# A change to a kernel

A Trainium2 kernel in Tile. Each change is traced through the code before it is run; then its result is given, and at the end why.

## The inputs

From the reference program:

~~~python
D_MODEL = 1024
BATCH = 1
SEQ = 256
DEPTH = 2
MIX_W = D_MODEL // 4
N_BRANCH = 4
CHUNK = 64
EPS = 1e-6
ROPE_BASE = 10000.0
CONV_K = 4
RET_HEADS = 4
RET_DK = MIX_W // RET_HEADS
RET_DV = MIX_W // RET_HEADS
SSD_HEADS = 4
SSD_P = MIX_W // SSD_HEADS
SSD_N = 128
SSD_GROUPS = 2
SSD_CONV_CH = MIX_W + 2 * SSD_GROUPS * SSD_N
GLA_HEADS = 4
GLA_DK = MIX_W // (2 * GLA_HEADS)
GLA_DV = MIX_W // GLA_HEADS
GLA_RANK = 16
GLA_TAU = 16.0
ML_HEADS = 4
ML_DK = MIX_W // ML_HEADS
ML_DV = MIX_W // ML_HEADS
D_FF = 2816
N_EXPERTS = 8
TOP_K = 2
EXPERT_FF = 2816
IN_SIZES = (
    MIX_W, MIX_W, MIX_W, MIX_W,
    MIX_W, SSD_CONV_CH, SSD_HEADS,
    GLA_HEADS * GLA_DK, GLA_HEADS * GLA_DK, MIX_W, MIX_W, GLA_RANK,
    2 * MIX_W, MIX_W, MIX_W, ML_HEADS, ML_HEADS,
    N_BRANCH * D_MODEL,
)
IN_COLS = sum(IN_SIZES)
MIX_WIDTH = D_MODEL
ATTN_WIDTH = MIX_WIDTH // 2
POOL_WIDTH = MIX_WIDTH - ATTN_WIDTH
HEAD_DIM = 64
N_HEADS = ATTN_WIDTH // HEAD_DIM
N_KV_HEADS = 2
def setup_inputs(seed=0):
    out = dict(first_inputs(seed))
    for name, value in second_inputs(seed + 1).items():
        if name != "x":
            out[name + "_2"] = value
    return out
def setup_inputs(seed=0):
    import zlib
    import numpy as np
    out = dict(_drawn_inputs(seed))
    spreads = {}
    factors = {'ret_norm_g': 7.205,
     'ssd_conv_b': 3.326,
     'ssd_norm_g': 4.197,
     'gla_b_alpha': 3.688,
     'gla_norm_g': 4.197,
     'ml_conv_b': 4.495,
     'ml_b_i': 64.0,
     'ml_norm_g': 8.0,
     'ffn_norm_g': 2.792,
     'b_in_2': 4.612,
     'g_pre_mix_2': 3.868,
     'g_post_mix_2': 4.072,
     'g_pre_ffn_2': 3.47,
     'g_post_ffn_2': 4.366}
    for name, (base, spread) in spreads.items():
        noise = np.random.default_rng([zlib.crc32(name.encode()), seed]).standard_normal(out[name].shape)
        drawn = base * np.exp(spread * noise) if base else spread * noise
        out[name] = jnp.asarray(drawn.astype(out[name].dtype))
    for name, factor in factors.items():
        out[name] = (out[name] * factor).astype(out[name].dtype)
    return out
~~~

## The kernel

This version passes the check below. Parts that the changes do not touch are left out, as marked.

~~~python
import math
import numpy as np
import concourse.bass as bass
import concourse.tile as tile
from concourse import mybir
F32 = mybir.dt.float32
F32R = mybir.dt.float32r
I32 = mybir.dt.int32
U32 = mybir.dt.uint32
AF = mybir.ActivationFunctionType
ALU = mybir.AluOpType
PSUM = bass.MemoryType.PSUM
AX = mybir.AxisListType
P = 128
T = 256
D = 1024
KD = D // P
FF = 2816
NF = FF // P
NE = 8
CAP = 128
EPS = 1e-6
NEG = -1.0e30
_SIZES = [("rq", 256), ("rk", 256), ("rv", 256), ("rg", 256), ("sz", 256), ("sx", 256), ("sb", 256), ("sc", 256),
          ("sdt", 4), ("gq", 128), ("gk", 128), ("gv", 256), ("gr", 256), ("ga", 16), ("mqkq", 256), ("mqkk", 256),
          ("mv", 256), ("mo", 256), ("mi", 4), ("mf", 4), ("gate", 4096)]
_OFF = {}
# ... lines 28 to 31 left out
WIN_ORDER = ["mqkq", "mqkk", "sx", "sb", "sc", "sz", "gr", "rg", "small|gq", "gk", "gv", "mv", "rq", "rk", "rv", "mo"]
SD_ROW, SI_ROW, SF_ROW, GA_ROW = 0, 32, 64, 96
class Layout:
    def __init__(self):
        self.at, self.n = {}, 0
    def add(self, name, n):
        self.at[name] = (self.n, n)
        self.n += n
def par_layout():
    p = Layout()
    for l in range(2):
        for n, w in (("mixg", 8), ("ffng", 8), ("sconvw", 24), ("sconvb", 6), ("mconvw", 16), ("mconvb", 4), ("retg", 2),
                     ("ssdg", 2), ("glag", 2), ("mlg", 2), ("glab", 1), ("ssdd", 2), ("sbias", 1), ("alog", 1), ("walpha", 128)):
            p.add(f"{n}{l}", w)
    p.add("fing", 8)
    p.add("adab", 96)
    p.add("router", 64)
    return p
def par2_layout():
    p = Layout()
    for l in range(2):
        for n, w in (("bin", 10), ("gprem", 8), ("gpostm", 8), ("gpref", 8), ("gpostf", 8),
                     ("pscale", 4), ("sinks", 8)):
            p.add(f"{n}2{l}", w)
    return p
def cst_layout():
    c = Layout()
    for n, w in (("bones", 128), ("perm", 128), ("cos", 256), ("sin", 256), ("cmask", 128),
                 ("lmask", 448), ("hm", 4), ("sgn", 1), ("fmask", 1)):
        c.add(n, w)
    return c
def cst2_layout():
    c = Layout()
    for n, w in (("perm2", 128), ("wmask", 384), ("rc", 64), ("inv", 1), ("invs", 1), ("triu", 128), ("iota", 256),
                 ("before", 64)):
        c.add(n, w)
    return c
PAR, PAR2, CST, CST2 = par_layout(), par2_layout(), cst_layout(), cst2_layout()
LEVELS = (64, 32, 16, 8, 4, 2, 1)
def constants():
    c = np.zeros((P, CST.n), np.float32)
    def put(name, a, arr=c, lay=CST):
        o, n = lay.at[name]
        arr[:, o:o + n] = np.asarray(a, np.float64).reshape(P, n).astype(np.float32)
# ... lines 76 to 128 left out
def host_arrays(i):
    i = {k: np.asarray(v) for k, v in i.items()}
    out = {}
    def cols(v):
        v = np.ascontiguousarray(v).reshape(-1, P)
        return v.T
    par, par2 = (np.zeros((P, q.n), np.float32) for q in (PAR, PAR2))
    def put(name, a, rows=slice(0, P)):
        arr, lay = (par, PAR) if name in PAR.at else (par2, PAR2)
        o, n = lay.at[name]
        arr[rows, o:o + n] = np.asarray(a).reshape(-1, n)
# ... lines 140 to 172 left out
    def kcols(w, width=256):
        return w.reshape(KD, P, -1, width).transpose(2, 1, 0, 3).reshape(-1, P, KD * width)
    def krows(w, nk=2):
        return w.reshape(-1, nk, P, D).transpose(0, 2, 1, 3).reshape(-1, P, nk * D)
    for l in range(2):
        w = i["w_in"][l]
        def c(n):
            return w[:, _OFF[n][0]:_OFF[n][0] + _OFF[n][1]]
# ... lines 181 to 189 left out
        w2 = i["w_in_2"][l]
# ... lines 191 to 199 left out
    def mcols(w):
        a = w[:, :, :2560].reshape(NE, 2, 4, P, 5, 512).transpose(0, 4, 1, 3, 2, 5).reshape(NE, 10, P, 2048)
        b = w[:, :, 2560:].reshape(NE, 8, P, 256).transpose(0, 2, 1, 3).reshape(NE, 1, P, 2048)
        return np.concatenate([a, b], 1).reshape(NE * 11, P, 2048)
# ... lines 204 to 206 left out
class Prog:
    def __init__(self, tc, a, out, stop=None):
        self.tc, self.nc, self.a, self.out, self.stop = tc, tc.nc, a, out, stop
        self.n = 0
        self.set, self.loaded, self.tabled, self.holds = None, None, [], []
    def tile(self, pool, shape, tag, dt=F32, bufs=None):
        self.n += 1
        return pool.tile(list(shape), dt, tag=tag, name=f"{tag}_{self.n}", bufs=bufs)
    def w(self, shape, tag, dt=F32, bufs=2):
        return self.tile(self.work, shape, tag, dt, bufs)
    def par(self, name, j=0, n=1, rows=slice(0, P)):
        lay, t = (PAR, self.par_t) if name in PAR.at else (PAR2, self.par2_t)
        o = lay.at[name][0] + j
        return t[rows, o:o + n]
    def cst(self, name):
        o, n = CST.at[name]
        return self.cst_t[:, o:o + n]
    def cst2(self, name):
        o, n = CST2.at[name]
        return self.cst2_t[:, o:o + n]
    def after(self, later, earlier):
        self.tc.add_manual_dep(later.ins, earlier.ins.name,
                               mybir.DependencyInfo(mybir.DependencyClass.NoSync, mybir.DependencyReason.DATA),
                               reason="activation tables in order")
    SETS = {"nle": "natural_log_exp_and_others", "silu": "silu_and_others", "sig": "sigmoid_and_others"}
    def group(self, name):
        if self.set == name:
            return
        self.set = name
        p = self.nc.scalar.preload_act_table_set(self.SETS[name])
        for i in self.tabled:
            self.after(p, i)
        if self.loaded is not None and not self.tabled:
            self.after(p, self.loaded)
        self.loaded, self.tabled = p, []
    def act(self, out, in_, func, **kw):
        i = self.nc.scalar.activation(out, in_, func, **kw)
        if func not in (AF.Copy, AF.Identity, AF.Square, AF.Abs):
            self.after(i, self.loaded)
            self.tabled.append(i)
        return i
    def wait(self, *ins, late=False):
        if late:
            for i in ins:
# ... lines 251 to 262 left out
    def in_order(self):
        return self.tc.manual_schedule(engines={self.nc.vector.engine, self.nc.scalar.engine})
    def stt(self, out, a, s, b, op0, op1):
        return self.nc.vector.scalar_tensor_tensor(out, a, s, b, op0, op1)
    def mul(self, out, a, b):
        return self.nc.vector.tensor_tensor(out, a, b, ALU.mult)
    def add(self, out, a, b):
        return self.nc.vector.tensor_tensor(out, a, b, ALU.add)
    def sub(self, out, a, b):
        return self.nc.vector.tensor_tensor(out, a, b, ALU.subtract)
    def split(self, hi, lo, src):
        return self.nc.scalar.copy(hi, src), self.sub(lo, src, hi.bitcast(F32))
    def mm3(self, out, lh, ll, rh, rl, start, stop):
        m = self.nc.tensor.matmul
        i = m(out, lh, rh, start=start, stop=False, skip_group_check=True)
        m(out, lh, rl, start=False, stop=False, skip_group_check=True)
        m(out, ll, rh, start=False, stop=stop, skip_group_check=True)
        return i
    def ps(self, tag):
        return self.tile(self.psum, [P, 512], tag, bufs=self.banks[tag])
    def slot(self, tag, n, dt=F32, where=None):
        base, more = self.BASE[tag], self.more.get(tag, 0)
        if where is None:
            i = self.turn.get(tag, 0)
            self.turn[tag] = (i + 1) % (base + more)
            where = "base" if i < base else "more"
        if where == "base":
            return self.tile(self.ring, [P, n], tag, dt, base)
        return self.w([P, n], tag + "x", dt, more)
    def chunk(self, src, n=2048, where=None, cuts=1, spare=None):
        raw = self.slot("raw", 2048, where=where)
        for j in range(0, n, n // cuts):
# ... lines 295 to 309 left out
    def ahead(self, cuts=1):
        self.first = [self.chunk(q, where="base", cuts=cuts) for q in self.next]
    def kmajor(self, halves, width):
        out = []
        for hi, lo in halves:
            h, l = (t.rearrange("p (k c) -> p k c", c=width) for t in (hi, lo))
            out += [(h[:, k], l[:, k]) for k in range(hi.shape[-1] // width)]
        return out
    def wmode(self, ps, ws, xh, xl, ncol=2, start=True, stop=True):
        for k, (wh, wl) in enumerate(ws):
            for c in range(ncol):
                cs = slice(c * P, (c + 1) * P)
                self.mm3(ps[:, c * T:(c + 1) * T], wh[:, cs], wl[:, cs], xh[:, k], xl[:, k],
                         start and k == 0 and c == 0, stop and k == len(ws) - 1)
    def tmode(self, ps, ws, xh, xl):
        for k, (wh, wl) in enumerate(ws):
            for b in range(2):
                ts = slice(b * P, (b + 1) * P)
                self.mm3(ps[:, b * T:(b + 1) * T], xh[:, k, ts], xl[:, k, ts], wh, wl, k == 0 and b == 0, k == len(ws) - 1)
    def small(self, shape, tag, bufs=2):
        return self.tile(self.pers, shape, tag, F32, bufs)
    def square_sums(self, n, scale=None, tag="mm", add=None):
        s = self.small([P, 512], "sqs")
        ps = self.ps(tag)
# ... lines 334 to 349 left out
    def rsqrt(self, ms, scale, eps=None):
        r = self.w([P, 512], "t2", bufs=self.TB) if ms.shape[-1] == 512 else self.small([P, T], "rstd")
        self.act(r, ms, AF.Ln, scale=scale, bias=self.eps)
        self.act(r, r, AF.Exp, scale=-0.5)
        return r
    def pair(self, dp):
        return self.x[:, 2 * dp:2 * dp + 2].rearrange("p k t -> p (k t)")
    def half(self, banks, k):
        return banks[k // 2][:, k % 2 * T:k % 2 * T + T]
    def begin(self, g, shift=None, fin=None, alias=False):
        nc = self.nc
        W = T if shift is None else T + 2
# ... lines 362 to 403 left out
            def final():
                for k in range(KD):
                    self.stt(self.x[:, k], self.x[:, k], fin(k), r1, ALU.mult, ALU.mult)
            return r, out, final
        return r, out
    def places(self, tags, W):
        if W == T:
            ps = self.ps(tags[0])
            return [ps[:, c * T:c * T + T] for c in range(2)]
        return [self.ps(t)[:, :W] for t in tags]
    def raw_step(self, out, ws, k):
        g, shift, hi, lo = self.un
        wh, wl = ws[k]
        dp, j = divmod(k, 2)
        return [self.mm3(out[c], wh[:, c * P:c * P + P], wl[:, c * P:c * P + P], hi[dp][:, j], lo[dp][:, j],
                         k == 0 and (c == 0 or shift is not None), k == KD - 1) for c in range(2)]
    def raw(self, chunk, *tags):
        out = self.places(tags, T if self.un[1] is None else T + 2)
        ws = self.kmajor(chunk, 256)
        for k in range(KD):
            self.raw_step(out, ws, k)
        return out
    def settle(self, r, urgent=None):
        g, shift = self.un[:2]
        hh = self.tile(self.pers, [P, KD, T], "hh", F32R, 1)
        hl = self.tile(self.pers, [P, KD, T], "hl", F32R, 1)
        hs = []
        def scaled(dp):
            hs.append(self.small([P, 2, T], "xg", 3))
            for j in range(2):
                k = 2 * dp + j
                self.stt(hs[dp][:, j], self.x[:, k], g(k), r, ALU.mult, ALU.mult)
# ... lines 436 to 451 left out
    def rstd_of(self, pieces, scale):
        ps = self.ps("sm")
        for n, x in enumerate(pieces):
            sq = self.small([P, 2, T], "xg", 3).rearrange("p k t -> p (k t)")
            self.act(sq[:, :T], x, AF.Square)
            self.nc.tensor.matmul(ps[:, :T], self.ones, sq[:, :T], start=n == 0, stop=n == len(pieces) - 1)
        return self.rsqrt(ps[:, :T], scale)
    def conv(self, ps, wname, bname, j0, pad, r=None):
# ... lines 460 to 474 left out
    def scores(self, h, k, q, ps):
        r, t = slice(64 * (h % 2), 64 * (h % 2) + 64), h // 2
        m = self.nc.tensor.matmul
        m(ps[:, 0:256], k[r, t, 0:128], q[r, t, :], start=True, stop=True)
        m(ps[:, 256:384], k[r, t, 128:256], q[r, t, 128:256], start=True, stop=True)
    def values(self, po, h, v, s, tile=None, vs=None):
        t, r = (h // 2, slice(64 * (h % 2), 64 * (h % 2) + 64)) if tile is None else tile
        vs = slice(64 * h, 64 * h + 64) if vs is None else vs
        m = self.nc.tensor.matmul
        m(po[r, t * T:(t + 1) * T], v[:, 0, vs], s[:, 0:256], start=t == 0, stop=False, skip_group_check=True)
        m(po[r, t * T + 128:(t + 1) * T], v[:, 1, vs], s[:, 256:384], start=False, stop=True, skip_group_check=True)
    def row(self, src, r, ps):
        self.nc.tensor.matmul(ps, self.ident[:, r:r + 1].to_broadcast([P, P]), src, start=True, stop=True)
    def seg(self, rows, r, colT, h):
        ps = self.ps("sm")
        self.row(rows, r + h, ps[:, :T])
        e = self.w([P, 384], "seg", bufs=2)
        c = self.w([P, 2, P], "segd", bufs=2)
        for b in range(2):
            self.stt(c[:, b], ps[:, b * P:(b + 1) * P], colT[:, b, r + h:r + h + 1], self.cst("cmask"), ALU.add, ALU.min)
        self.act(e.rearrange("p (b i) -> p b i", b=3)[:, 0::2], c, AF.Exp)
        self.act(e[:, 128:256], ps[:, 128:256], AF.Exp, bias=colT[:, 2, r + h:r + h + 1])
        return e
    def headnorm(self, o, g, gate, extra=None):
        nc = self.nc
        sq = self.w([P, 512], "t2", bufs=self.TB)
        self.act(sq, o, AF.Square)
        ps = self.ps("sm")
# ... lines 503 to 518 left out
    def ysplit(self, y):
        yh = self.w([P, 2, T], "yh", F32R, bufs=2)
        yl = self.w([P, 2, T], "yl", F32R, bufs=2)
        self.split(yh.rearrange("p c t -> p (c t)"), yl.rearrange("p c t -> p (c t)"), y)
        return yh, yl
    def gla(self, sm, gq, gk, l):
        nc = self.nc
        ps = self.ps("sm")
# ... lines 527 to 553 left out
        ps = self.ps("sm")
# ... lines 555 to 569 left out
            ps = self.ps("sm")
# ... lines 571 to 585 left out
            ps = self.ps("sm")
# ... lines 587 to 591 left out
    def mixers(self, l):
# ... lines 593 to 597 left out
        def chunk(n):
            if n == "gk":
                return self.chunk(self.a[f"wgk{l}"][0], 1024)
            return self.chunk(self.a[f"win{l}"][names.index(n)])
        def wps(n):
            ps = self.ps("mm")
            self.wmode(ps, self.kmajor(chunk(n), 256), hh, hl)
            return ps
        def new(tag="u", bufs=None):
            return self.w([P, 2, T], tag, bufs=bufs or self.UB)
        def flat(t):
            return t.rearrange("p c t -> p (c t)")
# ... lines 610 to 621 left out
        ps = wps("small|gq")
        sm, gq, gk = self.w([P, T], "sml", bufs=1), self.w([P, T], "gqs", bufs=1), self.w([P, T], "gks", bufs=1)
# ... lines 624 to 657 left out
        pt = self.ps("sm")
# ... lines 659 to 676 left out
        psk = self.ps("mm")
# ... lines 678 to 681 left out
        psv = self.ps("mm")
        self.tmode(psv, self.kmajor(chunk("gv"), 256), hh, hl)
        nc.scalar.copy(flat(gv), psv)
        po = self.ps("sm")
# ... lines 686 to 689 left out
        psv = self.ps("mm")
# ... lines 691 to 695 left out
            ps = self.ps("sm")
            self.scores(h, mk, mq, ps)
            self.stt(s[:, h], ps[:, :384], 0.125, e, ALU.mult, ALU.mult)
        po, pd, pe = self.ps("sm"), self.ps("sm"), self.ps("sm")
# ... lines 700 to 711 left out
        xs = new()
        pt = self.ps("sm")
        for b in range(2):
            for c in range(2):
                nc.tensor.transpose(pt[:, (2 * b + c) * P:(2 * b + c + 1) * P], sx[:, c, b * P:(b + 1) * P], self.ident)
        nc.scalar.copy(flat(xs), pt)
        s = self.w([P, 4, 384], "S", bufs=self.SB)
        for gi in range(2):
            ps = self.ps("sm")
# ... lines 721 to 726 left out
        po = self.ps("sm")
# ... lines 728 to 742 left out
            p2 = self.ps("sm")
# ... lines 744 to 750 left out
        rv = new()
        psv = self.ps("mm")
        self.tmode(psv, self.kmajor(chunk("rv"), 256), hh, hl)
        nc.scalar.copy(flat(rv), psv)
# ... lines 755 to 758 left out
            ps = self.ps("sm")
# ... lines 760 to 762 left out
        po = self.ps("sm")
# ... lines 764 to 779 left out
        for i, (n, (yh, yl)) in enumerate(order):
            gates = []
            for dp in range(4):
                ps = self.ps("mm")
                self.wmode(ps, self.kmajor(self.chunk(self.a[f"win{l}"][len(names) + 4 * n + dp]), 256), hh, hl)
                gt = self.w([P, 512], "gate", bufs=self.GT)
                nc.scalar.copy(gt, ps)
                gates.append(gt)
# ... lines 788 to 790 left out
            for dp in range(4):
                self.act(gates[dp], gates[dp], AF.Sigmoid)
                ps = self.ps("mm")
                self.wmode(ps, [(a[:, dp * 256:dp * 256 + 256], b[:, dp * 256:dp * 256 + 256]) for a, b in ws], yh, yl)
                if i == 0:
# ... lines 796 to 799 left out
        mh = self.tile(self.pers, [P, KD, T], "hh", F32R, 1)
        ml = self.tile(self.pers, [P, KD, T], "hl", F32R, 1)
# ... lines 802 to 805 left out
        for dp in range(4):
            ps = self.ps("mm")
            spare = None if dp < 2 else lambda: self.w([P, 2, T], "u", bufs=self.UB).bitcast(F32R).rearrange("p c t -> p (c t)")
            ws = self.kmajor(self.chunk(self.a[f"wout{l}"][dp], spare=spare), 256)
# ... lines 810 to 813 left out
        self.tail = lambda k: self.add(self.x[:, k], self.x[:, k], self.half(pss, k))
    def ffn(self, w1, w3, w2, begun, shifted=False, filler=0):
        r, out = begun
        acc = []
        nfp = NF // 2
        def second(f, gh, gl, where=None):
            ws = self.kmajor(self.chunk(w2[f], where=where), 1024)
            if f == nfp - 1:
                self.ahead()
            for dp in range(4):
                if f == 0:
                    acc.append(self.ps("mm"))
                self.wmode(acc[dp], [(a[:, dp * 256:dp * 256 + 256], b[:, dp * 256:dp * 256 + 256]) for a, b in ws], gh, gl,
                           start=f == 0, stop=f == nfp - 1)
        before = None
        for f in range(nfp):
            if f == 1:
                out = [self.raw(self.chunk(w[f]), *t) for w, t in ((w1, ("mm", "mm")), (w3, ("mm", "sm")))]
                hh, hl = self.settle(r, urgent)
                self.group("silu")
            pp = []
            for q, w in enumerate((w1, w3)):
                if f < 2:
                    t = self.w([P, 2, T], "t2", bufs=self.TB)
# ... lines 838 to 844 left out
                    ps = self.ps("sm")
                    self.wmode(ps, self.kmajor(self.chunk(w[f]), 256), hh, hl)
                    pp.append(ps)
            u = self.w([P, 512], "t2", bufs=self.TB)
            if f < 2 and shifted:
                for c in range(2):
                    uc = u[:, c * T:c * T + T]
                    self.act(uc, pp[0][0][:, c], AF.Silu, bias=pp[0][1][:, c:c + 1])
                    self.stt(uc, pp[1][0][:, c], pp[1][1][:, c:c + 1], uc, ALU.add, ALU.mult)
            else:
                self.act(u, pp[0], AF.Silu)
                self.mul(u, u, pp[1])
            gh = self.w([P, 2, T], "yh", F32R, bufs=self.YB)
            gl = self.w([P, 2, T], "yl", F32R, bufs=self.YB)
            urgent = self.split(gh.rearrange("p c t -> p (c t)"), gl.rearrange("p c t -> p (c t)"), u)
            if before is not None:
                second(*before)
            before = (f, gh, gl)
            if f == 1:
                self.wait(self.act(self.cact, self.cact, AF.Silu), late=True)
            if f:
                self.modulate(filler * f // (nfp - 1) - filler * (f - 1) // (nfp - 1))
        second(*before, where="more")
        return acc
    def ffn0(self, filler):
        self.group("nle")
        begun = self.begin(lambda k: self.par("ffng0", k))
        self.group("silu")
        acc = self.ffn(self.a["ffn1"], self.a["ffn3"], self.a["ffn2"], begun, filler=filler)
        self.tail = lambda k: self.add(self.x[:, k], self.x[:, k], self.half(acc, k))
    def route(self, ps, rcol):
        nc = self.nc
        def new(n=NE, bufs=1):
            self.n += 1
            return self.w([P, 2, n], f"r{self.n}", bufs=bufs)
        m = nc.tensor.matmul
        lg, sel, gate, rank, n, tmp = (new() for _ in range(6))
        nc.vector.tensor_copy(lg.rearrange("p b e -> p (b e)"), ps[:, :2 * NE])
        gt, eq = (self.w([P, 2, NE, NE], q, bufs=1) for q in ("gt", "eq"))
        mine, other = lg[:, :, :, None].to_broadcast([P, 2, NE, NE]), lg[:, :, None, :].to_broadcast([P, 2, NE, NE])
        nc.vector.tensor_tensor(eq, other, mine, ALU.is_equal)
        self.mul(eq, eq, self.cst2("before").rearrange("p (i j) -> p i j", i=NE)[:, None].to_broadcast([P, 2, NE, NE]))
        nc.vector.tensor_tensor(gt, other, mine, ALU.is_gt)
        self.add(gt, gt, eq)
        nc.vector.tensor_reduce(n, gt, AX.X, ALU.add)
        nc.vector.tensor_scalar(sel, n, 1.5, None, ALU.is_lt)
        ps = self.ps("sm")
        m(ps[:, 0:8], self.cst2("triu"), sel[:, 0], start=True, stop=True, skip_group_check=True)
        m(ps[:, 8:16], self.cst2("triu"), sel[:, 1], start=False, stop=False, skip_group_check=True)
        m(ps[:, 8:16], self.ones, sel[:, 0], start=False, stop=True, skip_group_check=True)
        nc.vector.tensor_copy(rank.rearrange("p b e -> p (b e)"), ps[:, :16])
        def rest():
            oh = [new(), new()]
            first = [new(1), new(1)]
            nc.vector.tensor_scalar(oh[0], n, 0.5, None, ALU.is_lt)
            self.sub(oh[1], sel, oh[0])
            for j in range(2):
                self.mul(tmp, oh[j], lg)
                nc.vector.tensor_reduce(first[j], tmp, AX.X, ALU.add)
            e, r = new(1), new(1)
            self.sub(e, first[1], first[0])
            self.mul(e, e, rcol[:, :, None])
            self.act(e, e, AF.Exp)
            nc.vector.tensor_scalar(r, e, 1.0, None, ALU.add)
            nc.vector.reciprocal(r, r)
            self.mul(e, e, r)
            self.mul(gate, oh[0], r.to_broadcast([P, 2, NE]))
            self.mul(tmp, oh[1], e.to_broadcast([P, 2, NE]))
            self.add(gate, gate, tmp)
            m(ps[:, 16:24], self.ones, sel[:, 0], start=False, stop=False, skip_group_check=True)
            m(ps[:, 16:24], self.ones, sel[:, 1], start=False, stop=True, skip_group_check=True)
            cnt = self.w([P, 1], "cnt", bufs=1)
            nc.vector.tensor_reduce(cnt, ps[:, 16:24], AX.X, ALU.max)
            return cnt
        return sel, gate, rank, rest
    def gather(self, sel, gate, rank, iota, meanwhile=None):
        nc = self.nc
        m = nc.tensor.matmul
        G = self.w([P, 2, CAP], "G", F32R, 2)
        Gg = self.w([P, 2, CAP], "Gg", F32, 2)
        for b in range(2):
            i = nc.vector.tensor_scalar(G[:, b], iota, rank[:, b], sel[:, b], ALU.is_equal, ALU.mult)
        if meanwhile is not None:
            self.holds = [(6, (self.sorted, i))]
            meanwhile()
        xh = self.w([P, KD, CAP], "xgh", F32R, 2)
        xl = self.w([P, KD, CAP], "xgl", F32R, 2)
        for q in range(2):
            for src, dst, eng in ((self.hth, xh, nc.scalar.copy), (self.htl, xl, nc.vector.tensor_copy)):
                ps = self.ps("sm")
                for k in range(4):
                    for b in range(2):
                        c = (4 * q + k) * P
                        m(ps[:, k * P:(k + 1) * P], src[:, b, c:c + P], G[:, b], start=k == 0 and b == 0, stop=b == 1,
                          skip_group_check=True)
                eng(dst[:, 4 * q:4 * q + 4], ps.rearrange("p (k s) -> p k s", k=4))
        for b in range(2):
            nc.vector.tensor_scalar(Gg[:, b], iota, rank[:, b], gate[:, b], ALU.is_equal, ALU.mult)
        pt = self.ps("sm")
        for b in range(2):
            nc.tensor.transpose(pt[:, b * P:(b + 1) * P], Gg[:, b], self.ident)
        for b in range(2):
            m(pt[:, T:T + 1], G[:, b].bitcast(F32), self.rcol[:, b:b + 1], start=b == 0, stop=b == 1, skip_group_check=True)
        st = self.w([P, T + 1], "St", bufs=2)
        nc.scalar.copy(st, pt[:, :T + 1])
        return xh, xl, st
    def width(self, f):
        return 512 if f < 5 else 256
    def up(self, cx, f, w1, w3, where=None, here=None):
        xh, xl, st = cx
        width = self.width(f)
        pp = []
        for n, w in enumerate((w1, w3)):
            ps = self.ps("mm")
            for j in range(2 if f < 5 else 1):
                ws = self.kmajor(here[j] if here is not None and n == 0 else self.chunk(w(2 * f + j), where=where), width)
                for k, (a, b) in enumerate(ws):
                    kk = 4 * j + k
                    self.mm3(ps[:, :width], xh[:, kk], xl[:, kk], a, b, kk == 0, kk == KD - 1)
            pp.append(ps)
        rs = st[:, T:T + 1]
        u = self.w([P, 512], "mu", bufs=2)
        self.act(u[:, :width], pp[0][:, :width], AF.Silu, scale=rs)
        self.stt(u[:, :width], pp[1][:, :width], rs, u[:, :width], ALU.mult, ALU.mult)
        return u
    def down(self, py, f, u, w2, where=None):
        nc = self.nc
        width = self.width(f)
        nk = width // P
        pt = self.ps("sm")
        for k in range(nk):
            nc.tensor.transpose(pt[:, k * P:(k + 1) * P], u[:, k * P:(k + 1) * P], self.ident)
        gh = self.w([P, 512], "mgh", F32R, 2)
        gl = self.w([P, 512], "mgl", F32R, 2)
        self.split(gh[:, :width], gl[:, :width], pt[:, :width])
        for j in range(nk // 2):
            ws = self.kmajor(self.chunk(w2(2 * f + j), where=where), 1024)
            for k, (a, b) in enumerate(ws):
                c = slice((2 * j + k) * P, (2 * j + k + 1) * P)
                for n in range(2):
                    ns = slice(512 * n, 512 * n + 512)
                    self.mm3(py[n], gh[:, c], gl[:, c], a[:, ns], b[:, ns], f == 0 and j == 0 and k == 0,
                             f == 5 and j == nk // 2 - 1 and k == 1)
    def scatter(self, cx, py):
        y = self.w([P, D], "my", bufs=2)
        for n in range(2):
            self.nc.scalar.copy(y[:, 512 * n:512 * n + 512], py[n])
        for dp in range(4):
            ps = self.ps("mm")
            for c in range(2):
                self.nc.tensor.matmul(ps[:, c * T:(c + 1) * T], y[:, (2 * dp + c) * P:(2 * dp + c + 1) * P], cx[2][:, :T],
                                      start=True, stop=True)
            self.add(self.pair(dp), self.pair(dp), ps)
    def moe(self):
        nc = self.nc
        m = nc.tensor.matmul
        self.group("nle")
        self.hth, self.htl = (self.tile(self.pers, [P, KD, T], n, F32R, 1).rearrange("p (b k) t -> p b (k t)", b=2) for n in ("hh", "hl"))
        pl = self.ps("sm")
        s = self.small([P, 512], "sqs")
        wr = self.small([P, KD, NE], "wr", 1)
        self.mul(wr, self.par("router", 0, KD * NE).rearrange("p (k e) -> p k e", k=KD),
                 self.par("ffng1", 0, KD)[:, :, None].to_broadcast([P, KD, NE]))
        for dp in range(4):
            for j in range(2):
                self.tail(2 * dp + j)
            hf = self.small([P, 2, T], "xg", 3)
            pt = self.ps("sm")
            for j in range(2):
                k = 2 * dp + j
                self.act(hf[:, j], self.x[:, k], AF.Copy, scale=self.par("ffng1", k))
                for b in range(2):
                    c = slice(b * P, b * P + P)
                    m(pl[:, b * NE:(b + 1) * NE], self.x[:, k, c], wr[:, k], start=k == 0 and b == 0, stop=k == KD - 1,
                      skip_group_check=True)
                    nc.tensor.transpose(pt[:, (2 * b + j) * P:(2 * b + j + 1) * P], hf[:, j, c], self.ident)
            sq = s if dp == 0 else self.small([P, 2, T], "xg", 3).rearrange("p k t -> p (k t)")
            self.act(sq, self.pair(dp), AF.Square)
            if dp > 0:
                nc.gpsimd.tensor_tensor(s, s, sq, ALU.add)
            self.sorted, _ = self.split(*(t[:, :, dp * 2 * P:(dp + 1) * 2 * P] for t in (self.hth, self.htl)),
                                        pt.rearrange("p (b c) -> p b c", b=2))
        self.rcol = self.w([P, 2], "rcol", bufs=1)
        sel, gate, rank, rest = self.route(pl, self.rcol)
        ps = self.ps("sm")
        for b in range(2):
            for j in range(2):
                m(ps[:, b:b + 1], s[:, j * T + b * P:j * T + b * P + P], self.ones[:, 0:1], start=b == 0 and j == 0, stop=j == 1,
                  skip_group_check=True)
        self.act(self.rcol, ps[:, :2], AF.Ln, scale=1.0 / D, bias=self.eps)
        self.act(self.rcol, self.rcol, AF.Exp, scale=-0.5)
        iota = self.cst2("iota")
        most = self.w([P, 1], "most", I32, 1)
        def meanwhile():
            nc.vector.tensor_copy(most, rest())
            self.group("silu")
        lists = self.tc.dram_tile([NE, P, 6], F32, name="lists")
        def args(e, j):
            return (t[:, :, e:e + 1] for t in (sel, gate, rank))
        def w(name, e):
            return lambda j: self.a[name][11 * e + j]
        def beyond():
            with self.tc.If(nc.values_load(most[0:1, 0:1], min_val=0, max_val=T) > CAP):
                with self.tc.For_i(0, NE, 1) as e:
                    mine = self.w([P, 3, 2, 1], "mine", bufs=1)
                    nc.sync.dma_start(mine.rearrange("p n b o -> p (n b o)"), lists[bass.ds(e, 1)].rearrange("e p c -> p (e c)"))
                    w1, w3, w2 = (lambda j, w=w: self.a[w][bass.ds(e * 11 + j, 1)].rearrange("e p c -> p (e c)")
                                  for w in ("moe1", "moe3", "moe2"))
                    cx = self.gather(mine[:, 0], mine[:, 1], mine[:, 2], iota[:, CAP:2 * CAP])
                    py = [self.ps("sm") for _ in range(2)]
                    for f in range(6):
                        u = self.up(cx, f, w1, w3, where="more")
                        self.down(py, f, u, w2, where="more")
                    self.scatter(cx, py)
        mid = NE // 2 - 1
        before, cx = None, self.gather(*args(0, 0), iota[:, :CAP], meanwhile)
        for e in range(NE):
            py = None
            for f in range(6):
                u = self.up(cx, f, w("moe1", e), w("moe3", e), here=self.first if e == 0 and f == 0 else None)
                if f == 4:
                    follow = None if e in (mid, NE - 1) else self.gather(*args(e + 1, 0), iota[:, :CAP])
                if before is not None:
                    self.down(*before[:4])
                    if before[1] == 5:
                        self.scatter(before[4], before[0])
                if f == 0:
                    py = [self.ps("sm") for _ in range(2)]
                before = (py, f, u, w("moe2", e), cx)
            if e == 0:
                packed = self.w([P, NE, 6], "packed", bufs=1)
                for n, t in enumerate((sel, gate, rank)):
                    nc.vector.tensor_copy(packed[:, :, 2 * n:2 * n + 2], t.rearrange("p b e -> p e b"))
                nc.sync.dma_start(lists.rearrange("e p c -> p e c"), packed)
                self.group("silu")
                self.cossin = self.rotary_tables()
            if e == mid:
                self.down(*before[:4])
                self.scatter(before[4], before[0])
                before = None
                beyond()
                follow = self.gather(*args(e + 1, 0), iota[:, :CAP])
            cx = follow
        self.ahead()
        self.down(*before[:4], where="more")
        self.scatter(before[4], before[0])
        self.tail = lambda k: None
    def rotary_tables(self):
        nc = self.nc
        pi = self.w([P, T], "pos", I32, 1)
        nc.sync.dma_start(pi, self.a["pos"])
        ang = self.w([P, T], "ang", bufs=1)
        nc.vector.tensor_copy(ang, pi)
        nc.vector.tensor_scalar(ang, ang, self.cst2("inv"), None, ALU.mult)
        k, t = self.w([P, T], "angk", bufs=1), self.w([P, T], "angt", bufs=1)
        magic = 1.5 * 2.0 ** 23
        for step in (2048.0, 1.0):
            nc.vector.tensor_scalar(k, ang, 1.0 / (2.0 * math.pi * step), magic, ALU.mult, ALU.add)
            nc.vector.tensor_scalar(k, k, -magic, None, ALU.add)
            rest = 2.0 * math.pi * step
            for n in range(4):
                if n < 3:
                    part = math.ldexp(math.floor(math.ldexp(math.frexp(rest)[0], 11)), math.frexp(rest)[1] - 11)
                else:
                    part = rest
                rest -= part
                self.stt(ang, k, -part, ang, ALU.mult, ALU.add)
        cos, sin = self.tile(self.pers, [P, T], "cos2", bufs=1), self.tile(self.pers, [P, T], "sin2", bufs=1)
        lim = 3.1415925
        nc.vector.tensor_scalar(t, ang, lim, -lim, ALU.min, ALU.max)
        self.act(sin, t, AF.Sin)
        nc.vector.tensor_scalar(sin, sin, self.cst2("invs"), None, ALU.mult)
        self.act(t, ang, AF.Abs)
        nc.vector.tensor_scalar(t, t, -1.0, math.pi / 2, ALU.mult, ALU.add)
        self.act(cos, t, AF.Sin)
        return cos, sin
    def modulate(self, n, raw=None, junk=None):
        nc = self.nc
        for _ in range(n):
            l, m = divmod(self.step, 48)
            self.step += 1
            t = self.w([P, D], "ada", bufs=3) if raw is None else raw()
            nc.sync.dma_start(t, self.a[f"ada{l}"][m])
            j = self.w([P, D], "junk", mybir.dt.bfloat16, 1) if junk is None else junk()
            self.wait(nc.vector.tensor_tensor_reduce(j, t, self.cact, 1.0, self.par("adab", self.step - 1), ALU.mult, ALU.add,
                                                     self.mod[l][:, m:m + 1]), late=True)
    def post(self, acc, g, gate):
        gg = self.small([P, 8], "gg")
        self.mul(gg, g, gate)
        put = self.square_sums(4, tag="sm", add=self.nc.vector.tensor_tensor)
        for dp in range(4):
            ms = put(dp, acc[dp])
        r = self.rsqrt(ms, 1.0 / D)
        def tail(k):
            t = self.w([P, 512], "t2", bufs=self.TB)[:, :T]
            self.stt(t, self.half(acc, k), gg[:, k:k + 1], r, ALU.mult, ALU.mult)
            self.add(self.x[:, k], self.x[:, k], t)
        self.tail = tail
    def gain(self, g, scale):
        gs = self.w([P, 8], "gs", bufs=2)
        self.stt(gs, scale, 1.0, g, ALU.add, ALU.mult)
        return gs
    def attention(self, l, mod, cos, sin):
# ... lines 1148 to 1162 left out
        def evac(ps, j, dst):
            self.mul(dst, ps[:, :T], r)
            self.add(bias[:, j:j + 1], ps[:, T:T + 1], bin_[:, j:j + 1])
            nc.scalar.activation(dst, dst, AF.Identity, bias=bias[:, j:j + 1])
        def rotate(c):
            n = c.stop - c.start
            ps = self.ps("sm")
            m(ps[:, :n * T], self.cst2("perm2"), qk[:, c].rearrange("p n t -> p (n t)"), start=True, stop=True)
            t = self.w([P, 512], "t2", bufs=4)
            tv, pv = (q[:, :n * T].rearrange("p (n t) -> p n t", n=n) for q in (t, ps))
            self.mul(qk[:, c], qk[:, c], cos[:, None].to_broadcast([P, n, T]))
            self.mul(tv, pv, sin[:, None].to_broadcast([P, n, T]))
            self.add(qk[:, c], qk[:, c], tv)
# ... lines 1176 to 1178 left out
        rotate(slice(0, 2))
        for n, p in enumerate(self.raw(self.chunk(win[1]), "mm", "mm")):
            evac(p, 2 + n, qk[:, 2 + n])
        rotate(slice(2, 4))
        v = self.w([P, 2, P], "v2", bufs=1)
        ps = self.ps("sm")
# ... lines 1185 to 1188 left out
        mx, sm = self.w([P, 8, 2], "mx", bufs=1), self.w([P, 8, 2], "smx", bufs=1)
# ... lines 1190 to 1197 left out
                ps = self.ps("sm")
# ... lines 1199 to 1211 left out
        mh, ml = (self.tile(self.pers, [P, KD, T], n, F32R, 1) for n in ("hh", "hl"))
        def values(j):
            po = self.ps("sm")
            for h in heads[4 * j:4 * j + 4]:
                pt = self.ps("sm")
                for q in range(3):
                    nc.tensor.transpose(pt[:, q * P:(q + 1) * P], pr[:, h, q * P:(q + 1) * P], self.ident)
                s = self.w([P, 384], "s2", bufs=3)
                nc.scalar.copy(s, pt[:, :384])
                kv = h // 4
                self.values(po, h, v, s, (h % 2, slice(64 * kv, 64 * kv + 64)), slice(64 * kv, 64 * kv + 64))
            c = slice(4 + 2 * j, 6 + 2 * j)
            self.split(*(t[:, c].rearrange("p k t -> p (k t)") for t in (mh, ml)), po)
        softmax(0)
        up = self.w([P, 4, T], "up", bufs=1)
        pw = self.w([P, 4, P], "pw", bufs=1)
        nc.sync.dma_start(pw.rearrange("p q d -> p (q d)"), self.a[f"poolw{l}"])
        def pool(j):
            ua, ub = self.w([P, 2, T + 16], "ua", bufs=2), self.w([P, 2, T + 16], "ub", bufs=2)
            for t in (ua, ub):
                nc.gpsimd.memset(t[:, :, :16], 0.0)
            for c, p in enumerate(self.raw(self.chunk(win[3 + j]), "mm", "mm")):
                evac(p, 6 + 2 * j + c, ua[:, c, 16:])
            nc.vector.tensor_copy(up[:, 2 * j:2 * j + 2], ua[:, :, 16:])
            src, dst = ua, ub
            for q in range(2 * j + 2):
# ... lines 1238 to 1241 left out
                if q >= 2 * j:
                    self.stt(up[:, q, 16:], dst[:, k, 32:], 1.0 / w, up[:, q, 16:], ALU.mult, ALU.subtract)
                    hd = self.w([P, 16], "hd", bufs=2)
                    self.mul(hd, dst[:, k, 16:32], self.cst2("rc")[:, 16 * q:16 * q + 16])
                    self.sub(up[:, q, :16], hd, up[:, q, :16])
                src, dst = dst, src
        def project(j):
            for q in (2 * j, 2 * j + 1):
                ps = self.ps("sm")
                m(ps[:, :T], pw[:, q], up[:, q], start=True, stop=True)
                sc = self.par("pscale" + g, q)
                self.act(mh[:, q], ps[:, :T], AF.Copy, scale=sc)
                self.stt(ml[:, q], ps[:, :T], sc, mh[:, q].bitcast(F32), ALU.mult, ALU.subtract)
        acc = []
        def out_chunk(j, where=None):
            ws = self.kmajor(self.chunk(self.a[f"wout2{l}"][j], where=where), D)
            if j == 3:
                self.ahead()
            k = slice(2 * j, 2 * j + 2)
            for dp in range(4):
                if j == 0:
                    acc.append(self.ps("mm"))
                c = slice(dp * 256, dp * 256 + 256)
                self.wmode(acc[dp], [(a[:, c], b[:, c]) for a, b in ws], mh[:, k], ml[:, k], start=j == 0, stop=j == 3)
# ... lines 1266 to 1277 left out
        out_chunk(1)
        out_chunk(2, "more")
        out_chunk(3, "more")
        self.post(acc, self.par("gpostm" + g, 0, 8), mod[:, 16:24])
    def ffn2(self, l, mod, filler):
        g = f"2{l}"
        self.group("nle")
        gs = self.gain(self.par("gpref" + g, 0, 8), mod[:, 32:40])
        begun = self.begin(lambda k: gs[:, k:k + 1], mod[:, 24:32])
        self.group("silu")
        acc = self.ffn(self.a[f"wg2{l}"], self.a[f"wu2{l}"], self.a[f"wd2{l}"], begun, True, filler)
        self.group("nle")
        self.post(acc, self.par("gpostf" + g, 0, 8), mod[:, 40:48])
    HOLD = 4
    UB, TB, GB, SB, GT, YB = 11, 4, 6, 2, 6, 2
    ADA = (12, 28, 12, 36, 8)
    BASE = {"raw": 3, "wh": 4, "wl": 4}
    def run(self):
        from contextlib import ExitStack
        tc, nc = self.tc, self.nc
        with ExitStack() as ctx:
            def pool(name, **kw):
                return ctx.enter_context(tc.tile_pool(name=name, bufs=1, **kw))
# ... lines 1301 to 1303 left out
            self.x = self.tile(self.pers, [P, KD, T], "x")
            self.par_t = self.tile(self.pers, [P, PAR.n], "par")
# ... lines 1306 to 1311 left out
            self.ident = self.tile(self.pers, [P, P], "ident")
            nc.sync.dma_start(self.ident, a["ident"])
            self.ones = self.tile(self.pers, [P, P], "ones")
            nc.vector.memset(self.ones, 1.0)
            self.par2_t = self.tile(self.pers, [P, PAR2.n], "par2")
            nc.sync.dma_start(self.par2_t, a["par2"])
            self.eps = self.tile(self.pers, [P, 1], "eps")
            nc.vector.memset(self.eps, EPS)
            self.mod = [self.tile(self.pers, [P, 48], f"mod{l}") for l in range(2)]
# ... lines 1321 to 1332 left out
            for n, (phase, self.more, *follow) in enumerate(phases):
# ... lines 1334 to 1337 left out
                with tc.tile_pool(name=f"work{n}", bufs=1, reuse_waits="tile") as self.work:
# ... lines 1339 to 1345 left out
    def load(self, name, n, tag):
        t = self.w([P, n], tag, bufs=1)
        self.nc.sync.dma_start(t, self.a[name])
        return t
# ... lines 1350 to 1364 left out
    def mix0(self):
        return self.mix(0)
    def mix1(self):
        return self.mix(1)
    def ff0(self):
        self.cact = self.load("cbc", D, "cact")
        self.ffn0(filler=self.ADA[1])
        if self.stop == "f0":
            return True
    def moe1(self):
        self.cst2_t = self.load("cst2", CST2.n, "cst2")
        self.moe()
        if self.stop == "f1":
            return True
    def att(self, l):
        self.cst2_t = self.load("cst2", CST2.n, "cst2")
        self.attention(l, self.mod[l], *self.cossin)
    def ffb(self, l):
        self.cact = self.load("cbc", D, "cact")
        self.ffn2(l, self.mod[l], self.ADA[3 + l])
        if l == 1 or self.stop == "b2l0":
            return True
    def att0(self):
        return self.att(0)
    def att1(self):
        return self.att(1)
    def ffb0(self):
        return self.ffb(0)
    def ffb1(self):
        return self.ffb(1)
_INS = [
# ... lines 1396 to 1401 left out
def kernel(**inputs):
# ... lines 1403 to 1406 left out
    for name, a in host_arrays({n: inputs[n] for n in _INS}).items():
        arrays[f"in_{name}_dram"] = a
        aps[name] = nc.dram_tensor(f"in_{name}_dram", a.shape, mybir.dt.from_np(a.dtype), kind="ExternalInput").ap()
    out = nc.dram_tensor("out_0_dram", [P, KD, T], F32, kind="ExternalOutput").ap()
# ... lines 1411 to 1416 left out
~~~

## The check

Each version is built for the chip and then run in the instruction-level simulator with its race detector on. The run must end, and the outputs must be finite and agree with the reference within bounds. A version can fail by a data race, a semaphore race, a deadlock, NaN or inf, wrong values, a read of memory that it has not written, or a refusal by the build. The simulator fills memory that was never written with NaN and refuses most reads of bytes that still belong to an earlier tile. Tile gives a tile its slot at its first write; tiles of one tag take their slots in the order in which the code first writes them, while other ready work may be reordered; a deadlock over slots is found when the kernel is built. The race detector takes semaphore waits and drains, with what follows from them, as order. Queue order serves between TensorE's matmuls and transposes, except in the row-tile case below; on another engine it does not order a compute instruction's write after an earlier compute instruction's read, whatever the distance. It also counts as data races, when nothing orders them, two engines on one PSUM bank and 32-partition quadrant, reads included; two matmuls from different row tiles of one tiling mode into one bank and quadrant; and two Pool instructions in which different Q7 cores both read or both write the same 16 partitions, the cores being counted from each operand's start partition. A wait on an engine's compute instruction covers its earlier compute instructions. Most reads of SBUF or PSUM bytes last written under another tensor's name are refused, padding included.

## Change 1, to the kernel above

~~~diff
--- before.py
+++ after.py
@@ -917,7 +917,7 @@
             nc.vector.tensor_reduce(cnt, ps[:, 16:24], AX.X, ALU.max)
             return cnt
         return sel, gate, rank, rest
-    def gather(self, sel, gate, rank, iota, meanwhile=None):
+    def gather(self, sel, gate, rank, iota, e, meanwhile=None):
         nc = self.nc
         m = nc.tensor.matmul
         G = self.w([P, 2, CAP], "G", F32R, 2)
@@ -927,8 +927,8 @@
         if meanwhile is not None:
             self.holds = [(6, (self.sorted, i))]
             meanwhile()
-        xh = self.w([P, KD, CAP], "xgh", F32R, 2)
-        xl = self.w([P, KD, CAP], "xgl", F32R, 2)
+        xh = self.w([P, KD, CAP], f"xgh{e % 2}", F32R, 1)
+        xl = self.w([P, KD, CAP], f"xgl{e % 2}", F32R, 1)
         for q in range(2):
             for src, dst, eng in ((self.hth, xh, nc.scalar.copy), (self.htl, xl, nc.vector.tensor_copy)):
                 ps = self.ps("sm")
@@ -945,12 +945,12 @@
             nc.tensor.transpose(pt[:, b * P:(b + 1) * P], Gg[:, b], self.ident)
         for b in range(2):
             m(pt[:, T:T + 1], G[:, b].bitcast(F32), self.rcol[:, b:b + 1], start=b == 0, stop=b == 1, skip_group_check=True)
-        st = self.w([P, T + 1], "St", bufs=2)
+        st = self.w([P, T + 1], f"St{e % 2}", bufs=1)
         nc.scalar.copy(st, pt[:, :T + 1])
         return xh, xl, st
     def width(self, f):
         return 512 if f < 5 else 256
-    def up(self, cx, f, w1, w3, where=None, here=None):
+    def up(self, cx, f, w1, w3, where=None, here=None, slot=None):
         xh, xl, st = cx
         width = self.width(f)
         pp = []
@@ -963,11 +963,11 @@
                     self.mm3(ps[:, :width], xh[:, kk], xl[:, kk], a, b, kk == 0, kk == KD - 1)
             pp.append(ps)
         rs = st[:, T:T + 1]
-        u = self.w([P, 512], "mu", bufs=2)
+        u = self.w([P, 512], f"mu{f % 2 if slot is None else slot}", bufs=1)
         self.act(u[:, :width], pp[0][:, :width], AF.Silu, scale=rs)
         self.stt(u[:, :width], pp[1][:, :width], rs, u[:, :width], ALU.mult, ALU.mult)
         return u
-    def down(self, py, f, u, w2, where=None):
+    def down(self, py, f, u, w2, where=None, whole=False):
         nc = self.nc
         width = self.width(f)
         nk = width // P
@@ -983,8 +983,8 @@
                 c = slice((2 * j + k) * P, (2 * j + k + 1) * P)
                 for n in range(2):
                     ns = slice(512 * n, 512 * n + 512)
-                    self.mm3(py[n], gh[:, c], gl[:, c], a[:, ns], b[:, ns], f == 0 and j == 0 and k == 0,
-                             f == 5 and j == nk // 2 - 1 and k == 1)
+                    self.mm3(py[n], gh[:, c], gl[:, c], a[:, ns], b[:, ns], (whole or f == 0) and j == 0 and k == 0,
+                             (whole or f == 5) and j == nk // 2 - 1 and k == 1)
     def scatter(self, cx, py):
         y = self.w([P, D], "my", bufs=2)
         for n in range(2):
@@ -1050,24 +1050,25 @@
                     nc.sync.dma_start(mine.rearrange("p n b o -> p (n b o)"), lists[bass.ds(e, 1)].rearrange("e p c -> p (e c)"))
                     w1, w3, w2 = (lambda j, w=w: self.a[w][bass.ds(e * 11 + j, 1)].rearrange("e p c -> p (e c)")
                                   for w in ("moe1", "moe3", "moe2"))
-                    cx = self.gather(mine[:, 0], mine[:, 1], mine[:, 2], iota[:, CAP:2 * CAP])
-                    py = [self.ps("sm") for _ in range(2)]
+                    cx = self.gather(mine[:, 0], mine[:, 1], mine[:, 2], iota[:, CAP:2 * CAP], 0)
                     for f in range(6):
-                        u = self.up(cx, f, w1, w3, where="more")
-                        self.down(py, f, u, w2, where="more")
-                    self.scatter(cx, py)
-        mid = NE // 2 - 1
-        before, cx = None, self.gather(*args(0, 0), iota[:, :CAP], meanwhile)
+                        u = self.up(cx, f, w1, w3, where="more", slot=1)
+                        py = [self.ps("mm") for _ in range(2)]
+                        self.down(py, f, u, w2, where="more", whole=True)
+                        self.scatter(cx, py)
+        before, cx = None, self.gather(*args(0, 0), iota[:, :CAP], 0, meanwhile)
         for e in range(NE):
             py = None
             for f in range(6):
                 u = self.up(cx, f, w("moe1", e), w("moe3", e), here=self.first if e == 0 and f == 0 else None)
                 if f == 4:
-                    follow = None if e in (mid, NE - 1) else self.gather(*args(e + 1, 0), iota[:, :CAP])
+                    follow = None if e == NE - 1 else self.gather(*args(e + 1, 0), iota[:, :CAP], e + 1)
                 if before is not None:
                     self.down(*before[:4])
                     if before[1] == 5:
                         self.scatter(before[4], before[0])
+                if e == 1 and f == 2:
+                    beyond()
                 if f == 0:
                     py = [self.ps("sm") for _ in range(2)]
                 before = (py, f, u, w("moe2", e), cx)
@@ -1078,12 +1079,6 @@
                 nc.sync.dma_start(lists.rearrange("e p c -> p e c"), packed)
                 self.group("silu")
                 self.cossin = self.rotary_tables()
-            if e == mid:
-                self.down(*before[:4])
-                self.scatter(before[4], before[0])
-                before = None
-                beyond()
-                follow = self.gather(*args(e + 1, 0), iota[:, :CAP])
             cx = follow
         self.ahead()
         self.down(*before[:4], where="more")
~~~

### Trace

1. The hunks, in order.
- `gather` gains the parameter `e`; no buffer.
- `xh`, `xl`: tags "xgh", "xgl" with 2 slots become `xgh{e % 2}`, `xgl{e % 2}` with 1 slot each; shape [128, 8, 128] F32R.
- `st`: tag "St" with 2 slots becomes `St{e % 2}` with 1 slot; `up` gains `slot`.
- `u`: tag "mu" with 2 slots becomes `mu{f % 2}` or `mu{slot}`, 1 slot each.
- `down` gains `whole`, which moves the start and stop flags on `py[n]`.
- `beyond`: gather with `e` = 0, `up` with `slot=1`, `py` taken from PSUM tag "mm" once per f, `scatter` once per f into `self.x`.
- Main loop: `mid` goes, `beyond()` is called at e = 1, f = 2.
- The drain block at `e == mid` is removed.

2. SBUF space. Each old tag had two slots; each is now two tags of one slot of the same shape. xgh stays 2 × 4096 B per partition, xgl likewise, St 2 × 1028 B before padding, mu 2 × 2048 B. The total does not grow.

3. Tags in the main loop. The first gather writes xgh0, xgl0, St0 for expert 0. At e = 0, f = 4, `self.gather(..., e + 1)` writes xgh1, xgl1, St1. At e = 1, f = 4 the gather for expert 2 needs xgh0 and St0. Is expert 0 done with them? xgh0 is last read by `up` at e = 0, f = 5. St0 is last read by `self.scatter(before[4], before[0])` at e = 1, f = 0. Both come before e = 1, f = 4. Middle trip: e = 4, f = 4 writes St1 for expert 5; expert 3's St1 was last read at e = 4, f = 0. Last trip: e = 6, f = 4 writes St1 for expert 7, read by the final `scatter`. With `mid` gone, e = 3, f = 4 now gathers expert 4, the same pattern as the other trips.

4. The tag mu. At step f, `up` writes mu{f % 2}, then `down` reads the u of step f − 1 from the other tag. At f = 2, mu0 held the u of f = 0, read by `down` at f = 1. Across experts: f = 5 writes mu1, the next f = 0 writes mu0, then `down` reads mu1, and f = 1 rewrites mu1. Every reader stands ahead of the next writer in the code.

5. What is live at `beyond()` (e = 1, f = 2)? The order in that trip is `up` (u of f = 2 into mu0), `down` of f = 1 (reads mu1), then `beyond()`. Live across the `If`: mu0 (read at f = 3), xgh1, xgl1, St1 (expert 1), and expert 1's `py`, two "sm" banks allocated at f = 0, first written at f = 1 by `down` of f = 0, and read at e = 2, f = 0. Inside the block the gather passes `0`, so it uses xgh0, xgl0, St0, whose last readers were found in step 3 at or before e = 1, f = 0. `slot=1` selects mu1, whose last reader is the `down` just above the call. No tile written inside names a one-slot tag that is held across the block. After it, mu1 is next written at f = 3 and xgh0 at f = 4.

6. PSUM "sm" across the block. Does the block need more "sm" banks than remain? The value of `self.banks` is in left-out lines. Two banks are held by expert 1's `py`. Inside, `gather` takes four `ps` and one `pt`, and `down` one `pt`; each is evacuated by its own copy or `split` without needing another "sm" tile, so one free bank is enough. The main loop already calls `down` with two `py` live, so at least three slots exist. The count suffices. What remains open: "sm" is a multi-slot tag with tiles live across an `If` and `For_i` that allocate from the same tag. Before the change the `mid` block drained `py` first, so this situation is new. The Trainium skill does not say how slots of a shared tag are given out inside a conditional block. The two held tiles have had their slots since their first write at f = 1, so the inner tiles can only take free ones.

7. PSUM "mm" inside the block. Per f: `up` takes two banks (`pp`), released by `self.act(u...)` and `self.stt(u...)`. `py` takes two, first written in `down` after the transposes of `u`, so after `pp` was read. `scatter` copies `py[n]` to `y`, then takes four `ps` in turn, each freed by `self.add(self.pair(dp), ...)`. No tile waits on a later one; `ffn` holds four `acc` banks of "mm", so four slots exist. Outside, the `pp` of e = 1, f = 2 is read before the block.

8. Flags with `whole=True`. For f = 0 to 4: width 512, nk = 4, j in 0..1, k in 0..1; start at j = 0, k = 0 for each n, stop at j = 1, k = 1. For f = 5: width 256, nk = 2, j = 0 only; start at k = 0, stop at k = 1. Each `py[n]` is a full [128, 512] tile of its own, so a start clears only its own bank; the Trainium skill, PSUM — Partial Sum Buffer, states that the first matmul clears written-bits over the bank holding its output and no other. Every column is written before the copy. With `whole=False` the expressions reduce to the old ones.

9. Values of the per-f scatter. `scatter` multiplies `y` by `cx[2][:, :T]`, the transposed gated one-hot, and adds to `self.x`. That is linear in `y`, so six partial scatters sum to the single one, up to fp32 rounding. Does the earlier update of `self.x` disturb later experts? `gather` reads `self.hth`, `self.htl`, `self.rcol`, not `self.x`. Only additions change order.

10. Inputs of the block. `most` is written in `meanwhile` during the first gather, now passed as the sixth positional argument after `0`, matching the signature. `lists` is stored at the end of e = 0, ahead of e = 1. `args` slices `sel`, `gate`, `rank`, untouched.

11. Weight slots and tables. Inside, `where="more"` uses the "x" tags through `self.w`; `self.turn` is not advanced when `where` is given. Chunks fetched outside before the call are consumed in an `up` or `down` ahead of the call. `chunk` and `wait` are partly left out. `self.after(i, self.loaded)` links inner Silu instructions to the preload outside, as the printed `act` shows; the set is "silu" from `self.group("silu")` in `meanwhile`, and `rotary_tables` precedes both the old and the new call site.

12. The removed block. It carried `down` and `scatter` of expert 3 and the gather of expert 4. With `before` no longer reset, e = 4, f = 0 runs `down` of (3, 5) and its `scatter`, and step 3 covers the gather. No work is lost or doubled, and no explicit wait went with it.

13. Weighing. No certain fault appears in the printed lines. The riskiest new access is the inner use of "sm" while expert 1's `py` stays open across the `If`, with the one-slot tags next: `slot=1` and the gather's `0` close the latter, and moving the inner `py` to `self.ps("mm")` leaves the block needing one "sm" bank. A slot deadlock or refusal at build remains possible but does not follow from any shown line. The version should pass.

Verdict before the run: it passes the check (chance of passing: 57 in 100).

### Result

The version deadlocked.

~~~text
DeadlockException: Deadlock detected!
Tile sm_1657_10111 (needed by I-10090, BassTileConditionalBlock from kernel.py::1047) is waiting for a slot of tag 'sm' of pool 'psum' (bufs=4); only 2 of that tag's slots are held (by sm_1578_9782, sm_1579_9783), but this control-flow block can't start until as many are free as its body uses.
Tile raw_1983_11443 (needed by I-11444, InstDMACopy from kernel.py::295) is waiting for a slot of tag 'raw' of pool 'ring' (bufs=3); all of that tag's slots are held by raw_1937_11242, raw_1943_11265, raw_1948_11287.
If the tiles on a line above must be live at the same time, raise bufs= for their tag or give some of them another tag.
  line 1406, in kernel: with tile.TileContext(nc, schedule_with_timeline_sim=True) as tc:
~~~

## Trying a fix

The "sm" line is the fault: of 4 slots, sm_1578 and sm_1579 hold two, and the If in `beyond` needs more than the two left before it may start. Those two are expert 1's `py`, first written by `down` at f = 1 and read only by `scatter` at e = 2, f = 0, behind the block. Its body draws 11 "sm" tiles per loop trip: five in `gather`, one in each of six `down` calls. Step 6 counted one at a time, but the block reserves its use beforehand. The moved call, `if e == 1 and f == 2:`, set this off. The "raw" line is likely a consequence, in later loads. A repair must enter with no `py` written: at f = 0, expert 0's is scattered and expert 1's untouched. Restoring the drain would undo the change.

~~~diff
--- before.py
+++ after.py
@@ -1068,5 +1068,5 @@
                     if before[1] == 5:
                         self.scatter(before[4], before[0])
-                if e == 1 and f == 2:
+                if e == 1 and f == 0:
                     beyond()
                 if f == 0:
~~~

At e = 1, f = 0 the call follows `down` of (0, 5) and expert 0's `scatter`, so all four "sm" slots can come free. That `down` was mu1's last reader and that `scatter` St0's; mu0, xgh1, xgl1 and St1 stay held, but the body names none of them. No buffer grows. The remaining risk is a similar reservation for another tag, such as "mm" or the left-out chunk slots, though their earlier tiles have readers ahead of the block. Chance of passing: 84 in 100.

The patched version passed the check.

The run confirms that the block can start once it is entered with no `py` held; the patched version was not run on a chip. That a repair "must" enter so was too strong: the message also names more slots or another tag. The patch cures the fault: the 'sm' slots are released by `scatter` ahead of the call, and every hunk of the change stays. It gives up only the later call point, f = 2. How many 'sm' slots the body reserves, beyond that it is more than the two left free, stays unmeasured, and no other printed place shows the same slip.

## Why change 1 failed

The deciding rule comes from the message: a conditional block starts only when as many slots of a tag are free as its body uses, so two free slots did not serve a body that could reuse a single one.

Before the change, the `if e == mid:` block ran `down` and `scatter` first, and so emptied `py` just before `beyond()`.

On a chip. The build stops while the instructions are being ordered, so no program exists and nothing reaches a chip.

The trace in hindsight. Step 6 reached the place and closed it wrongly: "so one free bank is enough". It counted the banks the body needs live at one moment, and assumed that tiles inside the `If` take and return slots one by one as in straight-line code. It then noted "this situation is new", yet step 13 repeated the false count in "leaves the block needing one "sm" bank" and concluded wrongly that the version should pass.

The printed code showed both the open `py` and the removed block that emptied it. Step 12's "no explicit wait went with it" is true, but the drain that went had freed the slots before the block. In the patched version the pipeline's own `scatter` at e = 1, f = 0 takes that part. The value 4 and the block's reservation rule come only from the message. The counts in steps 2 to 5, 7 and 8 hold.

To carry over. When a control-flow block such as a `tc.If` is put or moved where tiles may be live, list each tag its body allocates from and check whether a tile of that tag is held across the block and released only after it. Count the free slots against the slots that the body uses over its whole run, not against its momentary need. The patched body draws 11 "sm" tiles per trip from a tag of four slots and still starts.
